# A change to a kernel

A Trainium2 kernel in raw Bass. Each change is traced through the code before it is run; then its result is given, and at the end why.

## The inputs

From the reference program:

~~~python
D_MODEL = 1024
BATCH = 1
SEQ = 512
DEPTH = 2
GRID_W = 64
CTX_LEN = 256
MIX_WIDTH = D_MODEL
F_GROUPS = 4
F_CH = MIX_WIDTH // 2 // F_GROUPS
F_WIDTH = F_GROUPS * F_CH
H_DIFF = 4
DH = MIX_WIDTH // 2 // H_DIFF // 2
DV = 2 * DH
QK_WIDTH = H_DIFF * 2 * DH
ATT_WIDTH = H_DIFF * DV
F0 = 0
Q0 = F0 + F_WIDTH
K0 = Q0 + QK_WIDTH
V0 = K0 + QK_WIDTH
G0 = V0 + ATT_WIDTH
EVEN_IN = G0 + MIX_WIDTH
CONV_WIDTH = MIX_WIDTH
CONV_K = 3
ODD_IN = 4 * CONV_WIDTH
N_EVEN = (DEPTH + 1) // 2
N_ODD = DEPTH // 2
ROPE_BASE = 10000.0
Q_BLOCK = 128
EPS = 1e-6
ATTN_SCALE = DH ** -0.5
HEAD_DIM = 64
A_HEADS = 8
A_KV = 2
B_HEADS = 8
B_KV = 2
C_HEADS = 16
D_FF = 2816
WINDOW = 128
NA_KH = 8
NA_KW = 16
ROPE_THETA = 10000.0
EVEN_IN_2 = (A_HEADS + 2 * A_KV + B_HEADS + 2 * B_KV) * HEAD_DIM
EVEN_OUT = (A_HEADS + B_HEADS) * HEAD_DIM
ODD_IN_2 = 3 * C_HEADS * HEAD_DIM
ODD_OUT = C_HEADS * HEAD_DIM
NEG_INF = -1e30
_drawn_inputs = setup_inputs
def setup_inputs(seed=0):
    out = dict(first_inputs(seed))
    for name, value in second_inputs(seed + 1).items():
        if name != "x":
            out[name + "_2"] = value
    return out
def setup_inputs(seed=0):
    import zlib
    import numpy as np
    out = dict(_drawn_inputs(seed))
    spreads = {}
    factors = {'even_q_norm': 8.0,
     'even_k_norm': 8.0,
     'even_lambda_q1': 8.0,
     'even_subln': 6.927,
     'mix_norm_2': 2.692,
     'a_q_norm_2': 8.0,
     'a_k_norm_2': 8.0,
     'b_sink_2': 64.0,
     'c_rel_bias_2': 7.107}
    for name, (base, spread) in spreads.items():
        noise = np.random.default_rng([zlib.crc32(name.encode()), seed]).standard_normal(out[name].shape)
        drawn = base * np.exp(spread * noise) if base else spread * noise
        out[name] = __import__('jax').numpy.asarray(drawn.astype(out[name].dtype))
    for name, factor in factors.items():
        out[name] = (out[name] * factor).astype(out[name].dtype)
    return out
~~~

## The kernel

This version passes the check below. Parts that the changes do not touch are left out, as marked.

~~~python
import math
from contextlib import ExitStack
import concourse.bass as bass
from concourse import mybir
import numpy as np
P = 128
F32 = mybir.dt.float32
F32R = mybir.dt.float32r
ALU = mybir.AluOpType
ACT = mybir.ActivationFunctionType
AX = mybir.AxisListType
D = 1024
# ... lines 13 to 21 left out
KT = D // P
# ... lines 23 to 25 left out
SPLIT = 2
# ... lines 27 to 29 left out
SEGMENTS = [("ada0", 16), ("gate_in", 8), ("fourier", 4), ("k", 4), ("q", 4), ("v", 4), ("ada1", 32),
            ("even_out", 8), ("odd_in", 32), ("odd_out", 8), ("ffn0", 68), ("even2", 12),
            ("even2_out", 8), ("ffn1", 68), ("ffn2", 68), ("odd2_v", 8), ("odd2_qk", 16),
            ("odd2_out", 8), ("ffn3", 68)]
COUNT = dict(SEGMENTS)
RAW0, SPL0 = {}, {}
_r = _s = 0
for _name, _n in SEGMENTS:
    RAW0[_name], SPL0[_name] = _r, _s
# ... lines 39 to 69 left out
def build(nc, wstream, vecs, lams, xt, ctxt, cmat, rope, dft, wmask, nmask, nbias, out):
    with ExitStack() as ctx:
# ... lines 72 to 76 left out
        w_hi = sb("w_hi", [P, SPLIT, GW], F32R)
        w_lo = sb("w_lo", [P, SPLIT, GW], F32R)
# ... lines 79 to 87 left out
        still = sb("still", [P, 4])
        c_win = sb("c_win", [P, KT, 40])
        pb = ctx.enter_context(nc.psum_tensor("pb", [P, 8, 512], F32))
# ... lines 91 to 116 left out
        O_VY = [area(8192 + 4608 * s, 9, TOK) for s in range(2)]
# ... lines 118 to 135 left out
        PASSES = ((0, 0), (0, 1), (1, 0))
        W = (w_hi, w_lo)
# ... lines 138 to 141 left out
        s_group = sem("groups_multiplied")
        s_ada = sem("ada_groups_multiplied")
        s_ev = sem("banks_evacuated")
# ... lines 145 to 167 left out
        at = {n: sem("attn_" + n) for n in ("s", "mx", "e", "r", "p0", "p", "t", "hi", "lo", "o", "ob", "osq", "oss",
                                            "oln", "ors", "y", "yhi", "ylo")}
        bt = {n: sem("attn2_" + n) for n in ("s", "mx", "e", "es", "r", "p", "t", "hi", "lo", "o", "yhi", "ylo")}
        ct = {n: sem("attn3_" + n) for n in ("s", "mx", "e", "p", "t", "hi", "lo", "o", "yhi", "ylo", "qk_hi", "bm", "r")}
        ht = {n: sem("conv_" + n) for n in ("s", "yhi", "ylo")}
        ft = {n: sem("ffn_" + n) for n in ("s", "a", "ahi", "alo")}
        NORMS = ["n0", "n0c", "n1", "n2", "n3", "n4", "n5", "n6", "n7", "n8"]
        ns = {n: sem(f"norm_{n}") for n in ("sq", "acc", "ss", "ln", "rs", "t", "hi", "lo")}
        s_out = sem("stored")
        TILE0, tiles = {}, 0
        for name, n in [("gate_in", 8), ("fourier", 4), ("k", 4), ("q", 4), ("v", 4), ("even_out", 8),
                        ("odd_in", 32), ("odd_out", 8), ("ffn0", 52), ("even2", 12), ("even2_out", 8),
                        ("ffn1", 52), ("ffn2", 52), ("odd2_v", 8), ("odd2_qk", 16), ("odd2_out", 8),
# ... lines 181 to 183 left out
        FFN_X = {"ffn0": "n2", "ffn1": "n4", "ffn2": "n5", "ffn3": "n7"}
        FFN_NEXT = {"ffn0": "n3", "ffn1": "n5", "ffn2": "n6", "ffn3": "n8"}
        FFN_NUM = {"ffn0": 0, "ffn1": 1, "ffn2": 2, "ffn3": 3}
# ... lines 187 to 203 left out
        def _(sp):
            def free(seg, back, t=0):
                if seg.startswith("ada"):
                    base = 0 if seg == "ada0" else COUNT["ada0"]
                    sp.wait_ge(s_ada, t * RAW + (base + back + 1))
                else:
                    sp.wait_ge(s_split, t * RAW + (SPL0[seg] + back + 1))
# ... lines 211 to 213 left out
            for n, (seg, groups) in enumerate(SEGMENTS):
                order = EVEN2 if seg == "even2" else range(groups)
                for j in range(RAW):
                    if n > 0:
                        before, many = SEGMENTS[n - 1]
                        free(before, many - RAW + j)
                    load(RAW0[seg] + order[j], j)
                if seg == "even2":
                    for i in range(RAW, groups):
                        free(seg, i - RAW)
                        load(RAW0[seg] + order[i], i % RAW)
                elif groups > RAW:
                    with sp.Fori(1, groups // RAW) as t:
                        for j in range(RAW):
                            free(seg, j - RAW, t)
                            load(t * RAW + (RAW0[seg] + j), j)
        @block.gpsimd
        def _(pool):
            pool.memset(still[:, :], 0.0).then_inc(s_still, 1)
            pool.wait_ge(s_still, 1)
            def split(g, n, t=0, guard=True):
                j = n % RAW
                pool.wait_ge(s_raw[j], t * 16 + 16 * (g // RAW + 1))
                if guard:
                    pool.wait_ge(s_group, t * RAW + (n - SPLIT + 1))
                pool.tensor_tensor(still[:, 0:1], still[:, 1:2], still[:, 2:3], ALU.add)
                pool.tensor_scalar(w_hi[:, n % SPLIT, :], raw[:, j, :], 1.0, 1.0, ALU.mult, ALU.mult)\
                    .then_inc(s_hi, 1)
                pool.wait_ge(s_hi, t * RAW + (n + 1))
                pool.tensor_tensor(w_lo[:, n % SPLIT, :], raw[:, j, :], w_hi[:, n % SPLIT, :].bitcast(F32),
                                   ALU.subtract).then_inc(s_split, 1)
            masks = rt[:, 0:3, :].rearrange("p a b -> p (a b)")
            def bias_mask(w):
                hp, j = divmod(w, 4)
                cs = chunks_of(j)
                n, first, at_mask = P * len(cs), (cs[0] - j + 1) * P, BAND.index((j, cs[0])) * P
                if j == 0:
                    pool.wait_ge(s_nb[hp % 2], 16 * (hp // 2 + 1))
                if w >= 5:
                    pool.wait_ge(ct["t"], 2 * (w - 5) + 2)
                for side in range(2):
                    b0 = 3 * P * side + first
                    pool.tensor_tensor(O_P[2 * (w % 5) + side][:, 0:n], bias_buffer(hp)[:, b0:b0 + n],
                                       masks[:, at_mask:at_mask + n], ALU.add).then_inc(ct["bm"], 1)
            for seg, groups in SEGMENTS:
                if seg.startswith("ada"):
                    continue
                g0, n0 = RAW0[seg], SPL0[seg]
                if seg == "even_out":
                    for u in range(16):
                        p = pbuf(u)[:, 0:KEYS]
                        pool.wait_ge(at["r"], u + 1)
                        pool.tensor_scalar(p, p, tiny[:, 24 + 2 * (u % 2):25 + 2 * (u % 2)], 1.0, ALU.mult, ALU.mult)\
                            .then_inc(at["p0"], 1)
                    for i in range(groups):
                        split(g0 + i, n0 + i)
                    continue
                if seg == "even2":
                    for i in range(groups):
                        split(g0 + i, n0 + i)
                        if 2 <= i < 6:
                            half = E_VP[(i - 2) // 2][i % 2]
                            pool.memset(half.rearrange("p s k c -> p (s k c)").bitcast(F32), 0.0).then_inc(s_zero, 1)
                    continue
                if seg == "even2_out":
                    split(g0, n0)
                    for w in range(32):
                        if w == 30:
                            split(g0 + 1, n0 + 1)
                        n = TOK if w < 16 else P * len(chunks_of(w % 4))
                        pool.wait_ge(bt["r"], w + 1)
                        for side in range(2):
                            p = tb[:, P_ROWS[w % 3][side], 0:n]
                            pool.tensor_scalar(p, p, tiny[:, 40 + 2 * (w % 4) + side:41 + 2 * (w % 4) + side], 1.0,
                                               ALU.mult, ALU.mult).then_inc(bt["p"], 1)
                    for i in range(2, groups):
                        split(g0 + i, n0 + i)
                    continue
                if seg == "odd2_qk":
                    pool.wait_ge(s_ld["nmask"], 16)
                    pool.wait_ge(ns["lo"], norm0("n6", "lo") + KT)
                    for i in range(3):
                        split(g0 + i, n0 + i)
                    for w in range(32):
                        bias_mask(w)
# ... lines 299 to 304 stand in the diff
                if groups > RAW:
                    with pool.Fori(1, groups // RAW) as t:
                        for j in range(RAW):
                            split(g0 + j, n0 + j, t)
        @block.tensor
        def _(pe):
            def arrived(n, t=0):
                pe.wait_ge(s_split, t + (n + 1))
            def bank_free(tile_no, t=0):
                if not (isinstance(t, int) and tile_no + t < 4):
                    pe.wait_ge(s_ev, t + (tile_no - 3))
            def group(bank, n, rhs, ready=None, t=0, kn=KT, k0=0, first=True, last=True,
                      middle=None):
                arrived(n, t)
                for k in range(kn):
                    if middle and k == kn // 2:
                        middle()
                    if ready:
                        ready(k0 + k)
                    for i, (a, b) in enumerate(PASSES):
                        mm = pe.matmul(pb[:, bank, :], W[a][:, n % SPLIT, k * P:(k + 1) * P], rhs(b, k0 + k),
                                       start=(first and k == 0 and i == 0),
                                       stop=(last and k == kn - 1 and i == 2))
                mm.then_inc(s_group, 1)
            def two_groups(tile_no, n, rhs, ready):
                for i in range(2):
                    bank_free(tile_no + i)
                    arrived(n + i)
                steps = [(i, k) for k in range(KT // 2) for i in range(2)]
                steps += [(i, k) for i in range(2) for k in range(KT // 2, KT)]
                for i, k in steps:
                    ready(k)
                    for q, (a, b) in enumerate(PASSES):
                        mm = pe.matmul(pb[:, i, :], W[a][:, (n + i) % SPLIT, k * P:(k + 1) * P], rhs(b, k),
                                       start=(k == 0 and q == 0), stop=(k == KT - 1 and q == 2))
                    if k == KT - 1:
                        mm.then_inc(s_group, 1)
            def sum_squares(norm, bank=7, n=TOK):
                pe.wait_ge(ns["acc"], norm0(norm, "acc") + KT)
                pe.matmul(pb[:, bank, 0:n], ones, acc[:, 0:n], start=True, stop=True).then_inc(ns["ss"], 1)
            def h_ready(norm, part="lo"):
                return lambda k: pe.wait_ge(ns[part], norm0(norm, part) + k + 1)
            pe.wait_ge(s_csil, 1)
            for i in range(COUNT["ada0"]):
                if i == 8:
                    pe.wait_ge(s_ld["mat"], 16)
                    sum_squares("n0")
                if i == 12:
                    sum_squares("n0c", 6, CTX)
                pe.wait_ge(s_raw[i % RAW], 16 * (i // RAW + 1))
                q = i // 4
                for kk in range(2):
                    k = 2 * (i % 4) + kk
                    mm = pe.matmul(pb[0:8, 0, :], C_WIN[:, k, 6 - 2 * q:14 - 2 * q],
                                   raw[:, i % RAW, kk * TOK:(kk + 1) * TOK],
                                   start=(i == 0 and kk == 0), stop=(i == COUNT["ada0"] - 1 and kk == 1))
                mm.then_inc(s_ada, 1)
            def turn_rows(n, src, bank):
                for q in range(4):
                    mm = pe.transpose(pb[:, bank, n * q:n * q + n], src[0:n, q * P:(q + 1) * P], ident[0:n, 0:n])
                mm.then_inc(s_turned, 1)
            def ada_pair(u):
                for i in (2 * u, 2 * u + 1):
                    g = RAW0["ada1"] + i
                    pe.wait_ge(s_raw[g % RAW], 16 * (g // RAW + 1))
                    q = i // 4
                    for kk in range(2):
                        k, c = 2 * (i % 4) + kk, 2 * (i % 2) + kk
                        mm = pe.matmul(pb[32 * c:32 * c + 32, 0, :], c_win[:, k, 7 - q:39 - q],
                                       raw[:, g % RAW, kk * TOK:(kk + 1) * TOK], start=(i < 2),
                                       stop=(i >= COUNT["ada1"] - 2))
                    mm.then_inc(s_ada, 1)
            def fold_rows(src, bank):
                for q in range(4):
                    mm = pe.matmul(pb[:, bank, 8 * q:8 * q + 8], src[:, q * P:(q + 1) * P], fold, start=True, stop=True)
                mm.then_inc(s_turned, 1)
            pe.wait_ge(s_row, 1)
            turn_rows(8, tb[:, 2, :], 4)
            two_groups(TILE0["gate_in"], SPL0["gate_in"], lambda b, k: HA[b][:, k, 0:TOK], h_ready("n0"))
            for m in range(2, 8):
                bank_free(TILE0["gate_in"] + m)
                group(m % 4, SPL0["gate_in"] + m, lambda b, k: HA[b][:, k, 0:TOK])
            def fourier1(g):
                pe.wait_ge(s_ev, TILE0["fourier"] + g + 1)
                if g == 0:
                    pe.wait_ge(s_dft_lo, 3)
                for t in range(4):
                    if t % 2 == 0 and g > 0:
                        pe.wait_ge(s_fab_lo, 2 * g - 1 + t // 2)
                    for i, (a, b) in enumerate(PASSES):
# ... lines 395 to 398 left out
            def fourier2(g):
# ... lines 400 to 404 left out
                for t in range(4):
                    for part in range(2):
                        for i, (a, b) in enumerate(PASSES):
# ... lines 408 to 411 left out
            for m in range(6 + 1):
                if m < 4:
                    bank_free(TILE0["fourier"] + m)
                    group(m % 4, SPL0["fourier"] + m, lambda b, k: HA[b][:, k, 0:TOK])
# ... lines 416 to 430 left out
            for m in range(4):
# ... lines 432 to 435 left out
                pe.wait_ge(s_ev, TILE0["k"] + m - 1 if m >= 2 else TILE0["k"])
                arrived(n)
                for k in range(KT):
# ... lines 439 to 441 left out
                    for i, (a, b) in enumerate(PASSES):
                        w = W[a][:, n % SPLIT, k * P:(k + 1) * P]
# ... lines 444 to 446 left out
                mm.then_inc(s_group, 1)
            for m in range(4):
# ... lines 449 to 456 left out
                group(m % 4, SPL0["q"] + m, lambda b, k: HA[b][:, k, 0:TOK], middle=extras)
            pe.wait_ge(s_ev, TILE0["v"])
            pe.wait_ge(s_qrs, 16)
            for i in range(4):
                n = SPL0["v"] + i
                arrived(n)
                for kk in range(2):
                    k = 2 * i + kk
                    for t in range(6):
                        for q, (a, b) in enumerate(PASSES):
                            mm = pe.matmul(pb[:, t, :], HA[a][:, k, t * P:(t + 1) * P],
                                           W[b][:, n % SPLIT, kk * TOK:(kk + 1) * TOK],
# ... lines 469 to 471 left out
                mm.then_inc(s_group, 1)
            def scores_a(u):
# ... lines 474 to 477 left out
                for i, (a, b) in enumerate(PASSES):
                    for n0, n1, bank in ((0, TOK, 4), (TOK, KEYS, 5)):
                        for m in range(2):
                            rows = slice(64 * m, 64 * m + 64)
                            mm = pe.matmul(pb[:, bank + 2 * m, 0:n1 - n0], QA[a][rows, h, t * P:(t + 1) * P],
                                           KA[b][rows, h, n0:n1], start=(i == 0), stop=(i == 2))
                            if i == 2 and n0 > 0:
                                mm.then_inc(at["s"], 1)
            def turn_a(u):
                pe.wait_ge(at["p"], u + 1)
                for half in range(2):
                    if u >= 1:
                        pe.wait_ge(at["lo"], 2 * (u - 1) + half + 1)
                    elif half == 0:
                        pe.wait_ge(s_ev, TILE0["even_out"])
# ... lines 493 to 496 left out
            def values_a(p, part):
# ... lines 498 to 502 left out
                for k in range(3 * part, 3 * part + 3):
                    for i, (a, b) in enumerate(PASSES):
# ... lines 505 to 512 left out
            def even_out_half(m, k0):
                rhs = YA
                for k in range(k0, k0 + 4):
                    for i, (a, b) in enumerate(PASSES):
                        n = SPL0["even_out"] + m
                        mm = pe.matmul(pb[:, 4 + m % 4, :], W[a][:, n % SPLIT, k * P:(k + 1) * P], rhs[b][:, k, :],
                                       start=(k == 0 and i == 0), stop=(k == KT - 1 and i == 2))
                if k0:
                    mm.then_inc(s_group, 1)
            pe.wait_ge(s_vlo, 2)
            pe.wait_ge(s_qlo, 12)
            for u in range(21):
# ... lines 525 to 530 left out
                if u == 0:
                    pe.wait_ge(s_ev, TILE0["even_out"])
# ... lines 533 to 537 left out
                if u >= 8 and u % 4 == 0:
                    if u == 20:
# ... lines 540 to 543 left out
                        for m in range(2):
                            arrived(SPL0["even_out"] + m)
                        pe.wait_ge(at["ylo"], 4)
# ... lines 547 to 549 left out
            for k in range(4, KT):
                pe.wait_ge(at["ylo"], k + 1)
            even_out_half(0, 4)
            even_out_half(1, 4)
            for m in range(2, 8):
                if m >= 4:
                    bank_free(TILE0["even_out"] + m)
                arrived(SPL0["even_out"] + m)
# ... lines 558 to 561 left out
            for j in (2, 3):
                bank_free(TILE0["odd_in"] + j)
                group(j, SPL0["odd_in"] + j, lambda b, k: H[b][:, k, :])
            with pe.Fori(1, 8) as t:
                for j in range(4):
                    bank_free(TILE0["odd_in"] + j, t * 4)
                    group(j, SPL0["odd_in"] + j, lambda b, k: H[b][:, k, :], None, t * 4)
            for m in range(8):
                bank_free(TILE0["odd_out"] + m)
                group(m % 4, SPL0["odd_out"] + m, lambda b, k: YO[b][:, k, :],
                      (lambda k: pe.wait_ge(ht["ylo"], k + 1)) if m == 0 else None)
            def ffn(name):
                n0, t0, norm, i = SPL0[name], TILE0[name], FFN_X[name], FFN_NUM[name]
                for j in range(4):
                    bank_free(t0 + j)
                    group(j, n0 + j, lambda b, k: H[b][:, k, :], h_ready(norm) if j == 0 else None,
                          middle=(lambda: sum_squares(norm)) if j == 1 else None)
                with pe.Fori(1, JT // 2) as t:
                    for j in range(4):
                        bank_free(t0 + j, t * 4)
                        group(j, n0 + j, lambda b, k: H[b][:, k, :], None, t * 4)
                with pe.Fori(0, 2) as t:
                    for m in range(4):
                        bank_free(t0 + 44 + m, t * 4)
                        for c in range(3):
                            pe.wait_ge(ft["alo"], JT * i + min(8 * c + 8, JT))
                            group(m, n0 + 44 + 3 * m + c, lambda b, k: A_FFN[b][:, k, :], None, t * 12,
# ... lines 589 to 592 left out
            def even2_tile(m):
# ... lines 594 to 597 left out
                group(m % 4, SPL0["even2"] + m, lambda b, k: H[b][:, k, :], h_ready("n3") if m == 0 else None,
# ... lines 599 to 601 left out
            def turn_v(i):
                pe.wait_ge(s_ev, TILE0["even2"] + 11 + i)
# ... lines 604 to 608 left out
            def scores_b(w):
# ... lines 610 to 613 left out
                for q, (a, b) in enumerate(PASSES):
# ... lines 615 to 634 left out
            def values_b(half, side):
# ... lines 636 to 638 left out
                if side == 0 and half % 2 == 0 and head >= 1:
                    pe.wait_ge(bt["ylo"], head)
                pieces = (BANDED if g else GLOBAL)[half % 2]
                for c, (k, q0, q1) in enumerate(pieces):
                    for q, (a, b) in enumerate(PASSES):
# ... lines 644 to 649 left out
            pe.wait_ge(s_ev, TILE0["even2"] + 10)
# ... lines 651 to 656 left out
                if w == 0:
                    turn_v(0)
                if w == 1:
                    even2_tile(11)
                if w == 2:
                    turn_v(1)
                if w == 3:
                    pe.wait_ge(s_vlo, 6)
                if 2 <= w < 34:
                    turn_b(w - 2)
                if w >= 4:
                    values_b((w - 4) // 2, w % 2)
            for m in range(8):
                bank_free(TILE0["even2_out"] + m)
                if m == 2:
                    pe.wait_ge(bt["ylo"], 8)
                group(m % 4, SPL0["even2_out"] + m, lambda b, k: Y2[b][:, k, :],
                      (lambda k: pe.wait_ge(bt["ylo"], k + 1)) if m == 0 else None)
            ffn("ffn1")
            ffn("ffn2")
            for half in range(2):
                pe.wait_ge(s_ev, TILE0["odd2_v"])
                for i in range(4):
                    n = SPL0["odd2_v"] + 4 * half + i
                    arrived(n)
                    for kk in range(2):
                        k = 2 * i + kk
                        if half == 0:
                            pe.wait_ge(ns["lo"], norm0("n6", "lo") + k + 1)
                        for t in range(4):
                            for q, (a, b) in enumerate(PASSES):
                                mm = pe.matmul(pb[:, 4 * half + t, :], H[a][:, k, t * P:(t + 1) * P],
                                               W[b][:, n % SPLIT, kk * TOK:(kk + 1) * TOK],
                                               start=(k == 0 and q == 0), stop=(k == KT - 1 and q == 2))
                    mm.then_inc(s_group, 1)
            def scores_c(w):
                hp, j = divmod(w, 4)
                if w >= 1:
                    pe.wait_ge(ct["mx"], w)
                pe.wait_ge(s_ev, TILE0["odd2_qk"] + 2 * hp + 2)
                lo, hi = chunks_of(j)[0], chunks_of(j)[-1] + 1
                qq, kk = O_QK[hp % 2]
                for i, (a, b) in enumerate(PASSES):
                    for side in range(2):
                        rows = slice(64 * side, 64 * side + 64)
                        mm = pe.matmul(pb[:, C_BANKS[side], 0:(hi - lo) * P], qq[a][rows, j * P:(j + 1) * P],
                                       kk[b][rows, lo * P:hi * P], start=(i == 0), stop=(i == 2))
                        if i == 2:
                            mm.then_inc(ct["s"], 1)
            def turn_c(w):
                for side in range(2):
                    n = 2 * w + side
                    pe.wait_ge(ct["p"], n + 1)
                    if n >= 3:
                        pe.wait_ge(ct["lo"], n - 2)
                    for c in range(len(chunks_of(w % 4))):
                        mm = pe.transpose(pb[:, CT_BANKS[n % 3], c * P:(c + 1) * P],
                                          O_P[2 * (w % 5) + side][:, c * P:(c + 1) * P], ident)
                    mm.then_inc(ct["t"], 1)
            HALVES = [[(1, 0, 2), (0, 0, 2), (2, 1, 2)], [(2, 2, 4), (3, 2, 4), (1, 2, 3)]]
            def values_c(half, side):
                hp, which = divmod(half, 2)
                pe.wait_ge(ct["lo"], 4 * half + 2 + side + 1)
                if side == 0 and half >= 1:
                    pe.wait_ge(ct["ylo"], 2 * half)
                for c, (k, q0, q1) in enumerate(HALVES[which]):
                    o0 = 2 * P * side + (q0 - 2 * which) * P
                    for i, (a, b) in enumerate(PASSES):
                        mm = pe.matmul(pb[:, 7, o0:o0 + (q1 - q0) * P], O_VY[a][:, hp + 1, k * P:(k + 1) * P],
                                       O_PT[side][b][:, k, q0 * P:q1 * P], start=(c == 0 and i == 0),
                                       stop=(c == 2 and i == 2))
                mm.then_inc(ct["o"], 1)
            def qk_piece(n):
                m, piece = divmod(n, 4)
                if piece == 0:
                    pe.wait_ge(s_ev, TILE0["odd2_qk"] + (m - 1 if m > 1 else -4))
                    arrived(SPL0["odd2_qk"] + m)
                for k in (2 * piece, 2 * piece + 1):
                    for i, (a, b) in enumerate(PASSES):
                        mm = pe.matmul(pb[:, m % 2, :], W[a][:, m % SPLIT, k * P:(k + 1) * P], H[b][:, k, :],
# ... lines 737 to 742 stand in the diff
            for w in range(32 + 4):
                if w < 32:
                    scores_c(w)
                if 2 <= w < 34:
                    turn_c(w - 2)
                if w >= 4:
                    values_c((w - 4) // 2, w % 2)
# ... lines 750 to 759 stand in the diff
            act.dma_start(vec[:, :], vecs).then_inc(s_ld["vec"], 16)
            act.dma_start(x[:, :, :], xt).then_inc(s_ld["x"], 16)
            act.dma_start(tb[:, 4:8, :].rearrange("p a b -> p (a b)"), ctxt).then_inc(s_ld["ctx"], 16)
            act.dma_start(mat[:, :, :], cmat).then_inc(s_ld["mat"], 16)
            def norm_square(norm, k, src, n=TOK):
                if k >= 2:
                    act.wait_ge(ns["acc"], norm0(norm, "acc") + k - 1)
                act.activation(sq[k % 2][:, 0:n], src, ACT.Square).then_inc(ns["sq"], 1)
            def norm_rstd(norm, bank=7, n=TOK, dst=rstd):
                act.wait_ge(ns["ss"], norm0(norm, "ss") + 1)
                if norm == "n0c":
                    act.wait_ge(ns["rs"], norm0(norm, "rs"))
                act.activation(sd[:, 0:n], pb[:, bank, 0:n], ACT.Ln, scale=1.0 / D, bias=eps_col)\
                    .then_inc(ns["ln"], 1)
                act.wait_ge(ns["ln"], norm0(norm, "ln") + 1)
                act.activation(dst[:, 0:n], sd[:, 0:n], ACT.Exp, scale=-0.5).then_inc(ns["rs"], 1)
            def norm_hi(norm, k, dst, t_in, shift=None):
                act.wait_ge(ns["t"], norm0(norm, "t") + k + 1)
                if shift is None:
                    act.activation(dst, t_in, ACT.Copy).then_inc(ns["hi"], 1)
                else:
                    act.activation(dst, t_in, ACT.Identity, bias=shift).then_inc(ns["hi"], 1)
            eps_col = tiny[:, 0:1]
            act.wait_ge(s_ld["vec"], 16)
            act.wait_ge(s_czero, 2)
            act.activation(c_win[:, :, 7:8],
                           vec[:, VEC["cv"]:VEC["cv"] + 16].rearrange("p (k c) -> p k c", c=2)[:, :, 0:1],
                           ACT.Silu).then_inc(s_cwin, 1)
            act.activation(C_WIN[:, :, 6:8], vec[:, VEC["cv"]:VEC["cv"] + 16].rearrange("p (k c) -> p k c", c=2),
                           ACT.Silu).then_inc(s_csil, 1)
            act.preload_act_table_set(LN_EXP)
            act.wait_ge(s_ld["x"], 16)
            for k in range(KT):
                norm_square("n0", k, x[:, k, :])
            act.wait_ge(s_ld["ctx"], 16)
            act.wait_ge(ns["ss"], norm0("n0", "ss") + 1)
            ctx_in = tb[:, 4:8, :].rearrange("p a (b n) -> p (a b) n", n=CTX)
            for k in range(KT):
                norm_square("n0c", k, ctx_in[:, k, :], CTX)
            act.wait_ge(s_dve, 1)
            norm_rstd("n0")
            norm_rstd("n0c", 6, CTX, sq[0])
            act.wait_ge(s_ada, COUNT["ada0"])
            act.activation(tb[0:8, 2, :], pb[0:8, 0, :], ACT.Copy).then_inc(s_row, 1)
            for k in range(KT):
                norm_hi("n0", k, HA[0][:, k, 0:TOK], tb[:, k % 2, :], par[:, 32 + k:33 + k])
            for k in range(KT):
                norm_hi("n0c", k, HA[0][:, k, TOK:KEYS], tb[:, 2 + k % 2, 0:CTX], par[:, 40 + k:41 + k])
            act.dma_start(rt[:, :, :], rope).then_inc(s_ld["rope"], 16)
            act.wait_ge(ns["lo"], norm0("n0c", "lo") + 8)
            act.dma_start(nb[:, 0, 0:256], dft[:, 4096:4352]).then_inc(s_ld["dftc"], 16)
            act.dma_start(tb[:, :, :].rearrange("p a b -> p (a b)"), dft[:, 0:4096]).then_inc(s_ld["dft"], 16)
            for m in range(8):
                act.wait_ge(s_group, SPL0["gate_in"] + m + 1)
                act.activation(x[:, m, :], pb[:, m % 4, :], ACT.Silu).then_inc(s_ev, 1)
                if m == 3:
                    act.wait_ge(s_ld["dftc"], 16)
                    act.activation(DFTC[0], nb[:, 0, 0:256], ACT.Copy).then_inc(s_dft_hi, 1)
                if m in (4, 5):
                    act.wait_ge(s_ld["dft"], 16)
                    act.activation(DFTN[m - 4][0], tb[:, 4 * (m - 4):4 * (m - 4) + 4, :], ACT.Copy)\
                        .then_inc(s_dft_hi, 1)
            act.preload_act_table_set(LN_EXP)
            for m in range(6):
                if m < 4:
                    act.wait_ge(s_group, SPL0["fourier"] + m + 1)
                    if m >= 2:
                        act.wait_ge(s_f1, 2 * (m - 1))
                    act.activation(FU[m % 2][0], pb[:, m % 4, :], ACT.Copy).then_inc(s_fu_hi, 1)
                if 1 <= m < 5:
                    g = m - 1
                    for half in range(2):
                        act.wait_ge(s_f1, 2 * g + half + 1)
                        if g >= 2:
                            act.wait_ge(s_f2, g - 1)
                        act.activation(FAB[g % 2][0][:, 2 * half:2 * half + 2, :].rearrange("p a b -> p (a b)"),
                                       pb[:, 4 + half, :], ACT.Copy).then_inc(s_fab_hi, 1)
            def qk_square(c, bank):
                n = CALLS[c][5]
                act.activation(sq[n != TOK][:, 0:n], pb[:, bank, 0:n], ACT.Square).then_inc(s_qsq, 1)
# ... lines 840 to 851 left out
            for m in range(4):
                act.wait_ge(s_group, SPL0["k"] + m + 1)
# ... lines 854 to 857 left out
            for m in range(4):
                act.wait_ge(s_group, SPL0["q"] + m + 1)
                qk_square(8 + m, m % 4)
                qk_rest(8 + m, QA[0][:, m, :])
            for t in (4, 5, 0, 1, 2, 3):
                act.wait_ge(s_group, SPL0["v"] + 4)
# ... lines 864 to 906 left out
            act.wait_ge(at["ylo"], 8)
            act.dma_start(x[:, :, :], xt).then_inc(s_ld["x2"], 16)
            def next_norm(norm, m, evacuated):
                act.wait_ge(s_ev, evacuated)
# ... lines 911 to 933 left out
            with act.Fori(0, 8) as t:
                act.wait_ge(s_group, t * 4 + (SPL0["odd_in"] + 4))
                act.activation(tb[:, 3, :], pb[:, 3, :], ACT.Silu).then_inc(ht["s"], 1)
                act.wait_ge(s_ev, t * 4 + (TILE0["odd_in"] + 4))
# ... lines 938 to 940 left out
            def ffn(name):
                t0, i, nxt = TILE0[name], FFN_NUM[name], FFN_NEXT[name]
                with act.Fori(0, JT // 2) as t:
                    for j in range(2):
                        act.wait_ge(s_ev, t * 4 + (t0 + 2 * j + 1))
# ... lines 946 to 957 left out
            for m in range(10):
                act.wait_ge(s_group, SPL0["even2"] + m + 1)
# ... lines 960 to 1014 left out
            for half in range(2):
                for t in range(4):
                    act.wait_ge(s_group, SPL0["odd2_v"] + 4 * half + 4)
                    act.activation(O_VY[0][:, 4 * half + 1:4 * half + 5, t * P:(t + 1) * P],
# ... lines 1019 to 1023 left out
            def qk_hi(m):
                i, w = divmod(m, 2)
                if i >= 2:
                    act.wait_ge(ct["s"], 8 * (i - 1))
                act.wait_ge(s_group, SPL0["odd2_qk"] + m + 1)
                act.activation(O_QK[i % 2][w][0], pb[:, m % 2, :], ACT.Copy, scale=SCALE if w == 0 else 1.0)\
                    .then_inc(ct["qk_hi"], 1)
# ... lines 1031 to 1034 left out
            for w in range(32 + 5):
                if w % 2 == 1 and (w + 3) // 2 < 16:
                    qk_hi((w + 3) // 2)
                if w >= 6 and w % 2 == 0:
                    half = (w - 6) // 2
                    hp, which = divmod(half, 2)
                    act.wait_ge(ct["o"], 2 * half + 2)
                    for side in range(2):
                        rows = slice(64 * side, 64 * side + 64)
                        act.activation(O_VY[0][rows, hp, 2 * P * which:2 * P * (which + 1)],
                                       pb[rows, 7, 2 * P * side:2 * P * (side + 1)], ACT.Copy).then_inc(ct["yhi"], 1)
                if 1 <= w < 33:
                    v = w - 1
                    act.wait_ge(ct["r"], v + 1)
                    for side in range(2):
                        p, col = O_P[2 * (v % 5) + side][:, 0:P * len(chunks_of(v % 4))], 40 + 2 * (v % 4) + side
                        act.activation(p, p, ACT.Copy, scale=tiny[:, col:col + 1]).then_inc(ct["p"], 1)
                if 2 <= w < 34:
# ... lines 1053 to 1055 left out
                    if v % 2 == 0 and v >= 4:
                        act.wait_ge(ct["o"], 2 * (v // 2 - 1))
                    for side in range(2):
                        n = 2 * v + side
                        act.wait_ge(ct["t"], n + 1)
                        act.activation(O_PT[side][0][:, c0:c0 + cs, j * P:(j + 1) * P],
                                       pb[:, CT_BANKS[n % 3], 0:cs * P].rearrange("p (a b) -> p a b", a=cs),
                                       ACT.Copy).then_inc(ct["hi"], 1)
                if w < 32:
                    hp, j = divmod(w, 4)
                    act.wait_ge(ct["mx"], w + 1)
                    for side in range(2):
                        p, col = O_P[2 * (w % 5) + side][:, 0:P * len(chunks_of(j))], 2 * (w % 4) + side
                        act.activation(p, p, ACT.Exp, bias=tiny[:, 8 + col:9 + col],
                                       accum_out=tiny[:, 16 + col:17 + col]).then_inc(ct["e"], 1)
                    if j == 3 and hp + 2 < 8:
                        load_bias(hp + 2)
            tail("n7", TILE0["odd2_out"])
# ... lines 1074 to 1079 left out
        def _(dve):
# ... lines 1081 to 1097 left out
            for k in range(KT):
                norm_add("n0", k)
            dve.wait_ge(ns["ss"], norm0("n0", "ss") + 1)
# ... lines 1101 to 1130 left out
            dve.wait_ge(ns["rs"], norm0("n0", "rs") + 1)
            for k in range(KT + 1):
                if k < KT:
                    norm_now("n0", k, x[:, k, :], rstd, par[:, 16 + k:17 + k], tb[:, k % 2, :])
                if k >= 1:
                    q = k - 1
                    norm_lo("n0", q, HA[1][:, q, 0:TOK], HA[0][:, q, 0:TOK].bitcast(F32), tb[:, q % 2, :],
# ... lines 1138 to 1154 left out
            for m in range(6):
                if m < 4:
                    dve.wait_ge(s_fu_hi, m + 1)
                    if m == 0:
                        dve.wait_ge(s_ev, TILE0["fourier"])
                    dve.tensor_tensor(FU[m % 2][1], pb[:, m % 4, :], FU[m % 2][0].bitcast(F32), ALU.subtract)\
                        .then_inc(s_ev, 1)
# ... lines 1162 to 1173 left out
            def qk_gain(c, bank):
# ... lines 1175 to 1185 left out
                dve.scalar_tensor_tensor(tb[:, 1, :], pb[:, bank, :], scale, rt[:, 0 if gain is not None else 2, :],
                                         ALU.mult, ALU.mult).then_inc(s_ev, 1)
            def qk_done(c, evacuated, hi, lo):
                _, _, gain, scale, roped, n = CALLS[c]
                dve.wait_ge(s_qcx if n == CTX else s_ev, evacuated)
# ... lines 1191 to 1216 left out
            for n, t in enumerate((4, 5, 0, 1, 2, 3)):
                dve.wait_ge(s_vhi, n + 1)
                dve.tensor_tensor(VA[1][:, t, :], pb[:, t, :], VA[0][:, t, :].bitcast(F32), ALU.subtract)\
                    .then_inc(s_ev if t < 4 else s_vlo, 1)
# ... lines 1221 to 1229 left out
            for u in range(23):
# ... lines 1231 to 1252 left out
                if u >= 10 and u % 4 == 2:
                    h = (u - 10) // 4
                    dve.wait_ge(at["yhi"], 4 + h + 1)
                    dve.tensor_tensor(YA[1][:, 4 + h, :], nb[:, 4, :], YA[0][:, 4 + h, :].bitcast(F32),
                                      ALU.subtract).then_inc(at["ylo"], 1)
# ... lines 1258 to 1271 left out
                if 2 <= u < 6:
                    dve.wait_ge(at["yhi"], u - 1)
                    dve.tensor_tensor(YA[1][:, u - 2, :], x[:, u - 2, :], YA[0][:, u - 2, :].bitcast(F32),
                                      ALU.subtract).then_inc(at["ylo"], 1)
# ... lines 1276 to 1285 left out
            def update(norm, m, bank, scale, permute=False):
# ... lines 1287 to 1289 left out
                dve.scalar_tensor_tensor(xm, src, scale, xm, ALU.mult, ALU.add).then_inc(s_ev, 1)
            def tail(norm, seg, groups_per_tile, group0, tile0, scale, permute=False, bank0=0):
                for m in range(8):
                    dve.wait_ge(s_group, group0 + groups_per_tile * (m + 1))
                    if m == 0 and seg == "even_out":
                        dve.wait_ge(s_ld["x2"], 16)
                    update(norm, m, bank0 + m % 4, scale(m), permute)
                    if norm in LATER:
                        gain, i = LATER[norm]
                        dve.wait_ge(ns["hi"], norm0(norm, "hi") + m + 1)
                        dve.wait_ge(s_ev, tile0 + m + 1)
# ... lines 1301 to 1322 left out
            with dve.Fori(0, 8) as t:
# ... lines 1324 to 1328 left out
                n0, t0 = SPL0["odd_in"], TILE0["odd_in"]
                dve.wait_ge(s_group, t * 4 + (n0 + 1))
                dve.tensor_copy(tb[:, 0, :], pb[:, 0, :]).then_inc(s_ev, 1)
                dve.wait_ge(s_group, t * 4 + (n0 + 2))
                dve.wait_ge(s_ev, t * 4 + (t0 + 1))
                dve.tensor_tensor(padded[:, 1:TOK + 1], tb[:, 0, :], pb[:, 1, :], ALU.mult).then_inc(s_ev, 1)
                dve.wait_ge(s_ev, t * 4 + (t0 + 2))
# ... lines 1336 to 1340 left out
                dve.wait_ge(s_group, t * 4 + (n0 + 3))
                dve.tensor_tensor(tb[:, 2, :], tb[:, 1, :], pb[:, 2, :], ALU.mult).then_inc(s_ev, 1)
                dve.wait_ge(ht["s"], t + 1)
                dve.wait_ge(s_ev, t * 4 + (t0 + 3))
                dve.tensor_tensor(tb[:, 6, :], tb[:, 2, :], tb[:, 3, :], ALU.mult).then_inc(s_ev, 1)
                dve.wait_ge(ht["yhi"], t + 1)
                dve.tensor_tensor(tile(YO[1], t), tb[:, 6, :], tile(YO[0], t).bitcast(F32), ALU.subtract)\
                    .then_inc(ht["ylo"], 1)
            chain[0] += 8 * LINKS
            tail("n2", "odd_out", 1, SPL0["odd_out"], TILE0["odd_out"], lambda m: par[:, 72 + m:73 + m])
            def ffn(name):
                n0, t0, i = SPL0[name], TILE0[name], FFN_NUM[name]
                dve.wait_ge(ns["rs"], norm0(FFN_X[name], "rs") + 1)
                with dve.Fori(0, JT // 2) as t:
                    for j in range(2):
                        dve.wait_ge(s_group, t * 4 + (n0 + 2 * j + 1))
                        dve.tensor_tensor(tb[:, j, :], pb[:, 2 * j, :], rstd, ALU.mult).then_inc(s_ev, 1)
                        dve.wait_ge(s_group, t * 4 + (n0 + 2 * j + 2))
                        dve.tensor_tensor(tb[:, 4 + j, :], pb[:, 2 * j + 1, :], rstd, ALU.mult).then_inc(s_ev, 1)
                        dve.wait_ge(s_ev, t * 4 + (t0 + 2 * j + 2))
# ... lines 1361 to 1367 left out
                tail(FFN_NEXT[name], name, 3, n0 + 44, t0 + 44, lambda m: 0.5)
# ... lines 1369 to 1373 left out
            def v_copy(i):
                dve.wait_ge(s_group, SPL0["even2"] + 11 + i)
                dve.tensor_copy(tb[:, 6 + i, :], pb[:, 2 + i, :]).then_inc(s_ev, 1)
            c = 12
            for m in range(11):
                dve.wait_ge(s_group, SPL0["even2"] + m + 1)
# ... lines 1380 to 1405 left out
            for w in range(32 + 5):
# ... lines 1407 to 1435 left out
                if w >= 8 and w % 4 == 0:
                    head = (w - 8) // 4
                    dve.wait_ge(bt["yhi"], head + 1)
                    dve.tensor_tensor(Y2[1][:, head, :], pb[:, 2, :], Y2[0][:, head, :].bitcast(F32),
                                      ALU.subtract).then_inc(bt["ylo"], 1)
# ... lines 1441 to 1454 left out
            for half in range(2):
                for t in range(4):
                    dve.wait_ge(s_vhi, 10 + 4 * half + t + 1)
                    dst = [O_VY[s][:, 4 * half + 1:4 * half + 5, t * P:(t + 1) * P] for s in range(2)]
                    dve.tensor_tensor(dst[1], pb[:, 4 * half + t, :].rearrange("p (a b) -> p a b", a=4),
                                      dst[0].bitcast(F32), ALU.subtract).then_inc(s_ev, 1)
            def qk_lo(m):
                i, w = divmod(m, 2)
                dve.wait_ge(ct["qk_hi"], m + 1)
                dve.scalar_tensor_tensor(O_QK[i % 2][w][1], pb[:, m % 2, :], SCALE if w == 0 else 1.0,
                                         O_QK[i % 2][w][0].bitcast(F32), ALU.mult, ALU.subtract)\
                    .then_inc(s_ev, 1)
            qk_lo(0)
            qk_lo(1)
            for w in range(32 + 5):
                if w % 2 == 1 and (w + 3) // 2 < 16:
                    qk_lo((w + 3) // 2)
                if w >= 6 and w % 2 == 0:
                    half = (w - 6) // 2
                    hp, which = divmod(half, 2)
                    dve.wait_ge(ct["yhi"], 2 * half + 2)
                    for side in range(2):
                        rows, cols = slice(64 * side, 64 * side + 64), slice(2 * P * which, 2 * P * (which + 1))
                        dve.tensor_tensor(O_VY[1][rows, hp, cols], pb[rows, 7, 2 * P * side:2 * P * (side + 1)],
                                          O_VY[0][rows, hp, cols].bitcast(F32), ALU.subtract).then_inc(ct["ylo"], 1)
                if w < 32:
                    j, c, b = w % 4, 2 * (w % 4), 32 + 2 * (w % 2)
                    n = P * len(chunks_of(j))
                    dve.wait_ge(ct["s"], 2 * w + 2)
                    dve.wait_ge(ct["bm"], 2 * w + 2)
# ... lines 1485 to 1488 left out
                    dve.tensor_scalar(tiny[:, 8 + c:10 + c], tiny[:, b:b + 2], -1.0, None, ALU.mult)\
                        .then_inc(ct["mx"], 1)
                if 2 <= w < 34:
# ... lines 1492 to 1494 left out
                    for side in range(2):
                        dst = [O_PT[side][part][:, c0:c0 + cs, j * P:(j + 1) * P] for part in range(2)]
                        n = 2 * v + side
                        dve.wait_ge(ct["hi"], n + 1)
                        dve.tensor_tensor(dst[1], pb[:, CT_BANKS[n % 3], 0:cs * P].rearrange("p (a b) -> p a b", a=cs),
                                          dst[0].bitcast(F32), ALU.subtract).then_inc(ct["lo"], 1)
                if w < 32:
                    c = 2 * (w % 4)
                    dve.wait_ge(ct["e"], 2 * w + 2)
                    dve.reciprocal(tiny[:, 40 + c:42 + c], tiny[:, 16 + c:18 + c]).then_inc(ct["r"], 1)
            tail("n7", "odd2_out", 1, SPL0["odd2_out"], TILE0["odd2_out"], lambda m: 1.0, permute=True)
# ... lines 1506 to 1547 left out
def kernel(**inputs):
# ... lines 1549 to 1574 left out
    for n, (name, i) in enumerate(ffns):
# ... lines 1576 to 1579 left out
    qa, ka, va, qb, kb, vb = np.split(w2, [512, 640, 768, 1280, 1408], axis=1)
# ... lines 1581 to 1585 left out
    parts["odd2_qk"] = weave(feature(qkv[:, 0:1024]), feature(qkv[:, 1024:2048]))
    parts["odd2_out"] = feature(a["odd_w_out_2"][0])
# ... lines 1588 to 1625 left out
~~~

## The check

Each version is built for the chip and then run in the instruction-level simulator with its race detector on. The run must end, and the outputs must be finite and agree with the reference within bounds. A version can fail by a data race, a semaphore race, a deadlock, NaN or inf, wrong values, a read of memory that it has not written, or a refusal by the build. The simulator fills memory that was never written with NaN and refuses most reads of bytes that still belong to an earlier tile. The race detector takes semaphore waits and drains, with what follows from them, as order. Queue order serves between TensorE's matmuls and transposes, except in the row-tile case below; on another engine it does not order a compute instruction's write after an earlier compute instruction's read, whatever the distance. It also counts as data races, when nothing orders them, two engines on one PSUM bank and 32-partition quadrant, reads included; two matmuls from different row tiles of one tiling mode into one bank and quadrant; and two Pool instructions in which different Q7 cores both read or both write the same 16 partitions, the cores being counted from each operand's start partition. A wait on an engine's compute instruction covers its earlier compute instructions. Most reads of SBUF or PSUM bytes last written under another tensor's name are refused, padding included.

## Change 1, to the kernel above

~~~diff
--- before.py
+++ after.py
@@ -299,6 +299,12 @@
                         i = 3 if w == 0 else (w + 7) // 2
                         if (w == 0 or w % 2 == 1) and i < groups:
                             split(g0 + i, n0 + i)
+                        if w in (25, 27):
+                            split(RAW0["odd2_out"] + (w - 25) // 2, SPL0["odd2_out"] + (w - 25) // 2)
+                    continue
+                if seg == "odd2_out":
+                    for i in range(2, groups):
+                        split(g0 + i, n0 + i)
                     continue
                 for j in range(RAW):
                     split(g0 + j, n0 + j, guard=n0 + j >= SPLIT)
@@ -737,6 +743,19 @@
                                        start=(k == 0 and i == 0), stop=(k == KT - 1 and i == 2))
                 if piece == 3:
                     mm.then_inc(s_group, 1)
+            def out_c(m, k):
+                n = SPL0["odd2_out"] + m
+                if k == 0:
+                    pe.wait_ge(s_ev, TILE0["odd2_qk"] + (15 + m if m < 2 else 16))
+                    arrived(n)
+                pe.wait_ge(ct["ylo"], 4 * k + 4)
+                for i, (a, b) in enumerate(PASSES):
+                    mm = pe.matmul(pb[:, m, :], W[a][:, n % SPLIT, k * P:(k + 1) * P], O_VY[b][:, k, :],
+                                   start=(k == 0 and i == 0), stop=(k == KT - 1 and i == 2))
+                if k == KT - 1:
+                    mm.then_inc(s_group, 1)
+            OUT_C = {27: ((0, 0), (0, 1)), 28: ((0, 2), (0, 3)), 29: ((1, 0), (1, 1)), 30: ((1, 2), (1, 3)),
+                     31: ((0, 4), (1, 4)), 32: ((0, 5), (1, 5)), 34: ((0, 6),), 35: ((1, 6),)}
             assert SPL0["odd2_qk"] % SPLIT == 0
             for n in range(12):
                 qk_piece(n)
@@ -750,10 +769,15 @@
                 for n in (2 * w + 12, 2 * w + 13):
                     if n < 64:
                         qk_piece(n)
-            for m in range(8):
+                for m, k in OUT_C.get(w, ()):
+                    out_c(m, k)
+            for k in range(KT - 1):
+                out_c(2, k)
+            for m in range(3):
+                out_c(m, KT - 1)
+            for m in range(3, 8):
                 bank_free(TILE0["odd2_out"] + m)
-                group(m % 4, SPL0["odd2_out"] + m, lambda b, k: O_VY[b][:, k, :],
-                      (lambda k: pe.wait_ge(ct["ylo"], 4 * k + 4)) if m == 0 else None)
+                group(m % 4, SPL0["odd2_out"] + m, lambda b, k: O_VY[b][:, k, :])
             ffn("ffn3")
         @block.scalar
         def _(act):
~~~

### Trace

1. The diff, in order.
 - Pool, `odd2_qk` loop: `w in (25, 27)` adds `split(RAW0["odd2_out"] + (w - 25) // 2, ...)`, so output groups 0 and 1 are split early. It touches `raw`, `w_hi`, `w_lo`, `still`, `s_raw`, `s_group`, `s_hi`, `s_split`.
 - Pool, new `odd2_out` branch: splits 2..7, then `continue`, in place of the default RAW and Fori code.
 - PE, `out_c(m, k)`: one k step of output tile m into bank m, waiting `s_ev`, `s_split`, `ct["ylo"]`; it increments `s_group` at k = 7.
 - PE, `OUT_C`: puts (0, 0..6) and (1, 0..6) in loop trips 27 to 35.
 - PE, tail: `out_c(2, 0..6)`, then `out_c(0..2, 7)`, then ordinary groups 3..7 without the `ylo` callback.

2. Early split of group 0 on Pool. Write n0 for `SPL0["odd2_out"]`. At w = 25 the old expression gives i = (25 + 7) // 2 = 16, not below 16, so all 16 qk groups are already split (i = 15 at w = 23). `split` waits `s_group >= n0 - SPLIT + 1` = n0 - 1, i.e. qk group 14 finished. PE finishes it with piece 59, at w = 23 (2·23 + 13).
 Can Pool at w = 25 stall that trip? PE trip 23 has `scores_c(23)`, which needs `ct["mx"]` 23, hence DVE trip 22 and `bm` 46, all from Pool trips up to 22. No cycle here.

3. Early split of group 1, w = 27. The guard is n0, i.e. qk group 15 finished: piece 63 at PE trip 25. `scores_c(25)` needs `mx` 25, from Pool trip 24; `turn_c(23)` needs `p` of score trip 23. Piece 60 needs `arrived` of qk 15, split on Pool at w = 23. Pool's masks for 26 and 27 were issued ahead of this split. The guard can be met, and it orders each slot's overwrite after the slot's last matmul.

4. Do the raw loads arrive? SP loads the segment's first RAW groups after `free(before, many - RAW + j)`, that is, after splits of the last qk groups, which are at w = 23 or earlier. The RAW value is on a left-out line, but these loads depend on nothing that Pool issues after w = 25.

5. PSUM banks of `out_c(0, ·)` and `out_c(1, ·)`. qk uses `pb[:, m % 2, :]`, banks 0 and 1. For m = 0 the wait is `TILE0["odd2_qk"] + 15`, so `qk_lo(14)` has read bank 0; for m = 1 it is +16, so `qk_lo(15)` has read bank 1. ACT's `qk_hi` read comes before each through `ct["qk_hi"]`. `qk_lo(15)` runs at DVE w = 27, and (1, 0) is at PE trip 29.
 Could DVE need PE trip 29 to get there? Reaching 27 needs `ct["s"]` only through trips up to 26, and transposes, value matmuls and qk groups of earlier trips; no. The start flag clears only its own bank, as the Trainium skill's PSUM page says of `first_mm` (whole 2 KiB bank on the written quadrants), and banks 0 and 1 hold one open group each. The interleaved sums survive.

6. The `ylo` waits in trips 27 to 35. `out_c(0, 4)` at 31 wants 20, so half 9 done by DVE at w = 24. `out_c(0, 5)` at 32 wants 24: half 11, DVE w = 28. `out_c(0, 6)` at 34 wants 28: half 13, whose values PE issues at trips 30 and 31, and which DVE subtracts at w = 32. DVE trip 31 needs `scores_c(31)` and ACT's work on it, issued by PE at trip 31 before its out_c calls. These close by trip order.
 The operand `O_VY[b][:, k, :]` then holds y of pair k, both halves.

7. Bank 2 at the tail. `C_BANKS` and `CT_BANKS` are on left-out lines. Whichever holds bank 2, `values_c(15, 1)` waited for `ct["lo"]` 4·15 + 2 + 1 + 1 = 64, all transposes evacuated, and `turn_c(31)` waited for `ct["p"]` 64, which follows `mx` 32. Old readers of bank 2 are done.

8. Weight slots at the tail. SPLIT is 2, so groups n0 and n0 + 2 share slot n0 % 2. Is group 2 in SBUF when `out_c(2, 0)` runs? It executes `arrived(n)` with n = n0 + 2: `pe.wait_ge(s_split, n0 + 3)`. The third of those increments comes from Pool's new branch, `split(g0 + 2, n0 + 2)`, whose guard defaults to True:
 `pool.wait_ge(s_group, t * RAW + (n - SPLIT + 1))` = n0 + 2 - 2 + 1 = n0 + 1.

9. Who raises `s_group` to n0 + 1? The segments up to odd2_qk give n0 increments: the base's own readers use `SPL0[...] + m + 1` for the m-th group, and ada groups go to `s_ada`. The next increment must be an `out_c` with k == KT - 1 = 7. `OUT_C` lists k only up to 6: trips 34 and 35 do (0, 6) and (1, 6). The tail is
 `for k in range(KT - 1): out_c(2, k)` first, and only afterwards `for m in range(3): out_c(m, KT - 1)`.
 So `out_c(0, 7)`, which makes n0 + 1, sits behind `out_c(2, 0)` in the PE stream.

10. Following the values: PE stops at `s_split >= n0 + 3` with `s_split` = n0 + 2. Pool stops at `s_group >= n0 + 1` with `s_group` = n0. No other printed engine increments either semaphore. The Trainium skill's tensor engine page allows only LDWEIGHTS to be pulled ahead of matmuls; a later matmul cannot pass this PE wait. The circle is independent of timing: with two weight slots, tile 2's weights cannot exist until tile 0's last step is done.

11. Remaining places. Groups 3..7 use `bank_free(TILE0["odd2_out"] + m)`; m = 3 waits only for all qk evacuations, and bank 3's old readers are done by step 7. The dropped `ylo` callback is covered by `out_c(m, 7)`, which waits for 32. The shape `[P, 512]` per bank fits 2 KiB, and the operands are the same tensors and dtypes as in the removed call. ACT and DVE `tail("n7", ...)` only wait on `s_group` n0 + 1 and would starve too.

12. Weighing: banks, `ylo` ordering and early splits close, with no race found before the tail. The one fault is certain on every schedule: PE waits for split n0 + 2, which waits for the first output group, which is queued behind that wait. The forecast is a hang at `out_c(2, 0)`.

Verdict before the run: it deadlocks (chance of passing: 3 in 100).

### Result

The version deadlocked.

~~~text
DeadlockException: Deadlock detected!
simulate(): machine quiescent with 21 timeline(s) still parked — deadlock:
  core 0 I-11443: parked on SemWait { wait: SyncWait { sync_type: semaphore, id: 109, ant_name: Some("banks_evacuated"), wait_mode: sem_ge_imm, wait_value: Some(273), wait_reg: None }, receive_overhead_ns: 8 }
  core 0 I-13933: parked on SemWait { wait: SyncWait { sync_type: semaphore, id: 107, ant_name: Some("groups_multiplied"), wait_mode: sem_ge_imm, wait_value: Some(321), wait_reg: None }, receive_overhead_ns: 7 }
[cut]
~~~

## Trying a fix

Step 10 found this circle. `groups_multiplied` 321 is its n0 + 1, since `SPL0["odd2_out"]` is 320. `banks_evacuated` 273 is likely the first output tile's evacuation, starved behind it. The message is cut before `s_split`. Tiles 0 and 1 must finish before tile 2 starts.

~~~diff
--- before.py
+++ after.py
@@ -772,8 +772,8 @@
                 for m, k in OUT_C.get(w, ()):
                     out_c(m, k)
-            for k in range(KT - 1):
+            for m in range(2):
+                out_c(m, KT - 1)
+            for k in range(KT):
                 out_c(2, k)
-            for m in range(3):
-                out_c(m, KT - 1)
             for m in range(3, 8):
                 bank_free(TILE0["odd2_out"] + m)
~~~

`out_c(0, 7)` now needs only `ylo` 32 and raises `s_group` to 321, so Pool can split group 2 before PE needs it; `out_c(1, 7)` gives 322 for group 3. Group order and increment counts stay whole, and the early k steps remain in the loop. The risk is a race in banks 0 to 2 that the hang hid, because `C_BANKS` is left out; the waits printed cover the old readers, so a pass is likely. Chance of passing: 91 in 100.

The patched version passed the check.

The run confirms the order for the printed check; the patched version was not run on a chip. The patch cures the fault and gives up the attempt to overlap tile 2's first seven k steps with the wait for `ylo` 32. Two weight slots never allowed that overlap: group 2's split needs `out_c(0, 7)`, and `out_c(0, 7)` waits for `ylo` 32. "Tiles 0 and 1 must finish before tile 2 starts" is false: group 2's guard needs only tile 0, so `out_c(1, 7)` could follow `out_c(2, 6)`. The reading of 273 and the bank forecast lean on left-out lines.

## Why change 1 failed

The deciding rule is in the code: semaphore waits in two in-order streams, with each of the two weight slots held until its tile's last step. Before the change, `group` issued all of a tile's k steps before the next tile's `arrived`, which protected these lines. A chip would hang too (not run): the skill's tensor engine page lets only LDWEIGHTS move ahead, never a later matmul.

The trace in hindsight. The forecast was right, by the real cause. Steps 8 to 10 decided it. Step 11 is false in "ACT and DVE `tail("n7", ...)` only wait on `s_group` n0 + 1": ACT's `next_norm` has `act.wait_ge(s_ev, evacuated)`. Steps 7 and 11 on banks 2 and 3 rested on left-out bank lists, and step 4 on a left-out RAW. The deadlock settled nothing about those banks; the patched version, which runs tiles 2 and 3 there, passed with the race detector on.

To carry over. When matmuls of several tiles are interleaved over a weight buffer whose slots are reused, check that the last matmul that reads the group in a slot is issued before the first wait for the group that reuses it.
